# A change to a kernel

A Trainium2 kernel in raw Bass. Each change is traced through the code before it is run; then its result is given, and at the end why.

## The inputs

From the reference program:

~~~python
D_MODEL = 1024
BATCH = 1
SEQ = 512
DEPTH = 2
HALF = D_MODEL // 2
HGRN_HEADS = 4
HGRN_DIM = HALF // HGRN_HEADS
HGRN_CHUNK = 64
FOX_HEADS = 8
FOX_DIM = HALF // FOX_HEADS
LRU_WIDTH = HALF
LRU_BLOCKS = 8
LRU_BLOCK_DIM = LRU_WIDTH // LRU_BLOCKS
LRU_C = 8.0
CONV_WIDTH = 4
SB_HEADS = 8
SB_DIM = HALF // SB_HEADS
Q_BLOCK = 128
D_FF = -(-8 * D_MODEL // (3 * 256)) * 256
N_EVEN = (DEPTH + 1) // 2
N_ODD = DEPTH // 2
ALPHA = (2 * DEPTH) ** 0.25
BETA = (8 * DEPTH) ** -0.25
EVEN_IN = 7 * HALF + FOX_HEADS
ODD_IN = 2 * LRU_WIDTH + 3 * HALF
EPS = 1e-5
MLA_HEADS = 4
MLA_Q_LORA = 384
MLA_KV_LORA = 256
MLA_NOPE_DIM = 128
MLA_ROPE_DIM = 64
MLA_V_DIM = 128
MLA_WIDTH = MLA_HEADS * MLA_V_DIM
ROPE_THETA = 10000.0
MLSTM_HEADS = 4
MLSTM_HEAD_DIM = 64
MLSTM_WIDTH = MLSTM_HEADS * MLSTM_HEAD_DIM
MLSTM_CONV = 5
MLSTM_CHUNK = 64
FNET_GROUPS = 4
FNET_GROUP_DIM = 64
FNET_WIDTH = FNET_GROUPS * FNET_GROUP_DIM
MIX_WIDTH = MLA_WIDTH + MLSTM_WIDTH + FNET_WIDTH
def setup_inputs(seed=0):
    out = dict(first_inputs(seed))
    for name, value in second_inputs(seed + 1).items():
        if name != "x":
            out[name + "_2"] = value
    return out
def setup_inputs(seed=0):
    import zlib
    import numpy as np
    out = dict(_drawn_inputs(seed))
    spreads = {}
    factors = {'ev_fox_bf': 200.0,
     'hgrn_lb': 5.236,
     'ev_hgrn_norm_g': 8.0,
     'od_conv_b': 2.778,
     'od_gate_a_b': 8.0,
     'od_gate_x_b': 8.0,
     'ffn1_norm_2': 4.626,
     'mix_norm_2': 2.941,
     'mla_q_norm_2': 8.0,
     'mla_kv_norm_2': 8.0,
     'mlstm_conv_b_2': 3.094,
     'mlstm_i_bias_2': 8.0,
     'mlstm_head_norm_2': 22.623,
     'mlstm_skip_2': 8.0,
     'fnet_b_2': 14.085,
     'ffn2_norm_2': 6.132,
     'ple_gate_norm_2': 27.598,
     'ple_post_norm_2': 19.202,
     'final_norm_2': 21.867}
    for name, (base, spread) in spreads.items():
        noise = np.random.default_rng([zlib.crc32(name.encode()), seed]).standard_normal(out[name].shape)
        drawn = base * np.exp(spread * noise) if base else spread * noise
        out[name] = __import__('jax').numpy.asarray(drawn.astype(out[name].dtype))
    for name, factor in factors.items():
        out[name] = (out[name] * factor).astype(out[name].dtype)
    return out
~~~

## The kernel

This version passes the check below. Parts that the changes do not touch are left out, as marked.

~~~python
from collections import namedtuple
from contextlib import ExitStack, contextmanager
import numpy as np
import concourse.bass as bass
from concourse import mybir
F32 = mybir.dt.float32
F32R = mybir.dt.float32r
BF16 = mybir.dt.bfloat16
I32 = mybir.dt.int32
ACT = mybir.ActivationFunctionType
ALU = mybir.AluOpType
AX = mybir.AxisListType
P = 128
T = 512
NB = T // P
D = 1024
DT = D // P
HALF_T = 4
# ... lines 19 to 24 left out
HEADS = 8
HD = 64
MLA_HEADS = 4
# ... lines 28 to 64 left out
class WeightStream:
# ... lines 66 to 77 left out
    def fetch(self, sp, S, jobs, start=0):
# ... lines 79 to 94 left out
    def high(self, act, S, off, k, u, size):
# ... lines 96 to 99 left out
        self.nc.scalar.copy(self.hi[:, j % 2, 0:size], self.raw[:, s, 0:size]).then_inc(S.high_ready, 1)
# ... lines 101 to 106 left out
    def first(self, part, eng, S, ready):
# ... lines 108 to 111 left out
    def next(self, part, eng, S, off, k, u, lead=1):
# ... lines 113 to 130 left out
class Input:
# ... lines 132 to 159 left out
    def on_act(self, nc, C, act, S, ring):
# ... lines 161 to 163 left out
        for t in range(self.ready, self.tiles):
# ... lines 165 to 172 left out
            else:
                nc.scalar.copy(hi[:, t, :], self.scaled_tile(ring, t)).then_inc(S.x_high, 1)
# ... lines 175 to 209 left out
class Statistics:
    SEMS = " squared sq_added h_added row_sums stat_step var_ready centred taken stats_done table_in"
    def __init__(self, C, kind, eps, x=None, rstd=None, ahead=False):
# ... lines 213 to 233 left out
    def end_pe(self, nc, C, pe, S, h_done, h_done0, squares, sq_sum, h_sum):
# ... lines 235 to 247 left out
        if layer:
            for t in range(CENTRED, DT):
                nc.tensor.matmul(centred(C, t), C.ident, C.h[:, t, :], start=True, stop=False)
# ... lines 251 to 269 left out
    def end_act(self, nc, C, act, S, jobs=0):
# ... lines 271 to 286 left out
        mm = nc.tensor.matmul(bank[:, :], C.ident_bf, C.con_bf[:, :, :], start=True, stop=True)
# ... lines 288 to 327 left out
    def end_act(self, nc, C, act, S, jobs=0):
# ... lines 329 to 332 left out
def rstd_chain(nc, C, act, S, bank):
    act.wait_ge(S.row_sums, 1)
    nc.scalar.activation(C.rstd[:, :], bank[:, :], ACT.Ln, bias=C.eps[EPS_2]).then_inc(S.logged, 1)
    act.wait_ge(S.logged, 1)
# ... lines 337 to 339 left out
def linear_stage(nc, C, segments, source=None, stats=None, finish=None, side=None):
# ... lines 341 to 355 left out
def linear_block(nc, C, segments, jobs, source, stats, finish, side, ring, squares, sq_sum, h_sum):
    W = C.W
    xhi, xlo = source.into if source and source.into else (C.xhi, C.xlo)
    with stage(nc, LINEAR + (side.SEMS if side else "")) as S, nc.Block() as block:
# ... lines 360 to 368 left out
        def _(pe):
# ... lines 370 to 379 left out
            for g in segments:
# ... lines 381 to 403 left out
                else:
                    if seen_tok:
                        pe.wait_ge(S.evacuated_tok, NB * seen_tok)
                    for i in range(g.jobs):
                        pe.wait_ge(S.low_ready, g.off + i + 1)
                        for b in range(NB):
                            for q in range(g.kt):
# ... lines 411 to 415 left out
                                first, last = kt == 0, kt == g.jobs * g.kt - 1
                                mm = three(nc, out, xs, w, first, last)
# ... lines 418 to 431 left out
        def consume(eng, who, part):
            W.first(part, eng, S, S.high_ready if who == "act" else S.low_ready)
# ... lines 434 to 513 left out
def to_tiles(nc, dst, first=0, tiles=1, scale=1.0, func=ACT.Copy):
    def write(act, S, k, u, t, psum):
        at = first + tiles * u + t + tiles * 4 * k
        return nc.scalar.activation(dst[:, bass.ds(at, 1), :], psum[:, :], func, scale=scale)
    return write
def to_token_rows(nc, dst):
    def write(dve, S, b, psum):
        return nc.vector.tensor_copy(dst[:, b, :], psum)
# ... lines 522 to 544 left out
def ffn_stage(nc, C, keep, scale, source, stats):
# ... lines 546 to 548 left out
    with ExitStack() as ctx:
# ... lines 550 to 553 left out
        with stage(nc, "multiplied high_ready low_ready gate_ready hid_ready hid_high hid_low "
# ... lines 555 to 591 left out
            def _(act):
# ... lines 593 to 597 left out
                def up(k, u):
# ... lines 599 to 605 left out
                    else:
                        act.wait_ge(S.hid_ready, u // 2 + 3 + 2 * k)
                        nc.scalar.copy(hhi[:, bass.ds(u // 2 + 2 * k, 1), :],
# ... lines 609 to 640 left out
            def _(dve):
                dve.sem_inc(S.hid_ready, 2)
                W.first(W.low, dve, S, S.low_ready)
# ... lines 644 to 680 left out
def rms_ffn_stage(nc, C, scale, gain=None, summed=None, after=None, p_dram=None):
# ... lines 682 to 685 left out
    with ExitStack() as ctx:
        hhi = ctx.enter_context(sbuf(nc, "hidden_high", [P, FT, T], F32R))
        hlo = ctx.enter_context(sbuf(nc, "hidden_low", [P, FT, T], F32R))
        with stage(nc, "multiplied high_ready low_ready x_high x_low row_sums table_in logged rstd_in "
# ... lines 690 to 731 left out
            def _(act):
# ... lines 733 to 742 left out
                def up(k, u):
# ... lines 744 to 750 left out
                    else:
                        act.wait_ge(S.hid_ready, u // 2 + 3 + 2 * k)
                        nc.scalar.copy(hhi[:, bass.ds(u // 2 + 2 * k, 1), :],
# ... lines 754 to 817 left out
def second_in_stage(nc, C, L, prj, mv, mix, lat_hi, lat_lo, M, qs, kn, v):
# ... lines 819 to 835 left out
    if True:
        rq = (C.sq_sum[:, :], C.sq_last[:, :])
        with stage(nc, "multiplied high_ready low_ready evacuated evacuated_tok tiled row_sums table_in logged "
# ... lines 839 to 916 left out
            def _(act):
# ... lines 918 to 920 left out
                for j in range(jobs):
                    if j < jobs - 1:
                        W.job(W.high, act, S, j + 2)
                    if j == 0:
                        act.wait_ge(S.row_sums, 2)
                        nc.scalar.activation(C.rstd[:, :], C.bank[6][:, :], ACT.Ln,
                                             bias=C.eps[EPS_2]).then_inc(S.logged, 1)
                        nc.scalar.activation(x_col, C.bank[7][:, 0:NB], ACT.Ln,
                                             bias=C.eps[EPS_2]).then_inc(S.logged, 1)
                        act.wait_ge(S.logged, 2)
# ... lines 931 to 948 left out
                    if j == gates_job + 1:
                        act.wait_ge(S.evacuated, 4 + gates_job + 1)
                        nc.scalar.copy(kr[0:HD, :], prj[0:HD, 11, :]).then_inc(S.k_copied, 1)
                        nc.scalar.copy(kr[HD:P, :], prj[0:HD, 11, :]).then_inc(S.k_copied, 1)
# ... lines 953 to 988 left out
            def _(dve):
# ... lines 990 to 1012 left out
                def convolve(t):
# ... lines 1014 to 1017 left out
                    src, dst = prj[:, 5 + t, :], M.xc[:, t, :]
                    def tap(j):
                        return C.par("m_conv_w", 10 * L + 2 * j + t)
                    chain(nc.vector.tensor_scalar(dst, src, tap(2), C.par("m_conv_b", 2 * L + t), ALU.mult, ALU.add))
                    for n, j in enumerate((0, 1, 3, 4)):
                        s = j - 2
                        o, i = (slice(-s, T), slice(0, T + s)) if s < 0 else (slice(0, T - s), slice(s, T))
                        ins = nc.vector.scalar_tensor_tensor(dst[:, o], src[:, i], tap(j), dst[:, o], ALU.mult,
# ... lines 1026 to 1043 left out
                def sum_halves(g):
                    dve.wait_ge(S.evacuated, 4 + 11 + g)
                    first, second = mix[:, 1 + g, 0:T // 2], mix[:, 1 + g, T // 2:]
                    nc.vector.tensor_tensor(prj[:, 9 + g, 0:T // 2], first, second, ALU.add).then_inc(S.halved, 1)
                    nc.vector.tensor_tensor(prj[:, 9 + g, T // 2:], first, second, ALU.subtract).then_inc(S.halved, 1)
# ... lines 1049 to 1062 left out
                for j in range(jobs):
# ... lines 1064 to 1109 left out
                    if j in n_of:
                        n, tiles = n_of[j], 4 if j == kn_job else 3
                        dst, r = ([kn[:, t, :] for t in range(4)], rq[1]) if j == kn_job else (
                            q_tile[3 * (j - uq):], rq[0])
                        dve.wait_ge(S.lat_rstd, 2)
                        for t in range(tiles):
# ... lines 1116 to 1120 left out
                            nc.vector.tensor_tensor(dst[t], C.bank[(n + t) % 4][:, :], r,
# ... lines 1122 to 1164 left out
                mm = nc.tensor.matmul(C.bank[6][:, :], C.ones_mean, sq[:, t, :], start=t == 0,
                                      stop=t == DT - 1)
            mm.then_inc(S.summed, 1)
def final_norm_stage(nc, C, out):
    with sbuf(nc, "result", [P, DT, T], F32) as res, stage(nc, "scaled stored") as S, \
            nc.Block() as block:
        @block.vector
        def _(dve):
            for t in range(DT):
                nc.vector.scalar_tensor_tensor(res[:, t, :], C.h[:, t, :], C.par("final_norm", t),
                                               C.rstd[:, :], ALU.mult, ALU.mult).then_inc(S.scaled, 1)
        @block.sync
        def _(sp):
            for t in range(0, DT, 2):
                sp.wait_ge(S.scaled, t + 2)
                sp.dma_start(out[:, t:t + 2, :], res[:, t:t + 2, :]).then_inc(S.stored, 16)
# ... lines 1181 to 1188 stand in the diff
        def sb(name, shape):
# ... lines 1190 to 1196 stand in the diff
        inv = sb("inv_total", [P, n_units])
        with stage(nc, "scored top_ready bias_ready exp_done turned turned_used summed_v inv_ready "
                       "normed o_turned o_used" + (side.SEMS if side else "")) as S, nc.Block() as block:
            @block.tensor
            def _(pe):
                for n in range(n_units + 3):
                    if side:
                        side.on_pe(nc, C, pe, S, n)
                    if n < n_units:
                        if n >= 2:
                            pe.wait_ge(S.exp_done, n - 1)
                        scores(pe, C.bank[n % 2], units[n][1], units[n][0],
                               keys(n)).then_inc(S.scored, 1)
                    m = n - 1
                    if 0 <= m < n_units:
                        pe.wait_ge(S.exp_done, m + 1)
                        if m >= 2:
                            pe.wait_ge(S.turned_used, m - 1)
                        for b in range(keys(m) // P):
                            mm = nc.tensor.transpose(C.bank[2 + m % 2][:, b * P:(b + 1) * P],
                                                     probs[:, m % 2, b * P:(b + 1) * P], C.ident)
                        mm.then_inc(S.turned, 1)
                    m = n - 2
                    if 0 <= m < n_units:
                        pe.wait_ge(S.turned_used, m + 1)
                        if m >= 2:
                            pe.wait_ge(S.normed, m - 1)
                        h = units[m][1]
                        nk = keys(m) // P
                        tile = h * width // P * P
                        for b in range(nk):
                            mm = nc.tensor.matmul(C.bank[4 + m % 2][:, 0:P],
                                                  probs_t[:, m % 2, b * P:(b + 1) * P],
                                                  v[:, b, tile:tile + P],
# ... lines 1231 to 1245 stand in the diff
            def _(act):
                for n in range(n_units + 4):
                    if n < n_units:
                        act.wait_ge(S.bias_ready, n + 1)
                        if n >= 2:
                            act.wait_ge(S.turned, n - 1)
                        nc.scalar.activation(probs[:, n % 2, 0:keys(n)], C.bank[n % 2][:, 0:keys(n)],
                                             ACT.Exp, bias=bias[:, n:n + 1], scale=scale,
                                             accum_out=total[:, n:n + 1]).then_inc(S.exp_done, 1)
# ... lines 1255 to 1266 stand in the diff
                    if n < n_units:
                        dve.wait_ge(S.scored, n + 1)
                        nc.vector.tensor_reduce(top[:, n:n + 1], C.bank[n % 2][:, 0:keys(n)], AX.X,
                                                ALU.max).then_inc(S.top_ready, 1)
                        dve.wait_ge(S.top_ready, n + 1)
                        nc.vector.tensor_scalar(bias[:, n:n + 1], top[:, n:n + 1], -scale, None,
                                                ALU.mult).then_inc(S.bias_ready, 1)
                    m = n - 1
                    if 0 <= m < n_units:
                        dve.wait_ge(S.turned, m + 1)
                        if m >= 2:
                            dve.wait_ge(S.summed_v, m - 1)
                        nc.vector.tensor_copy(probs_t[:, m % 2, 0:keys(m)],
# ... lines 1280 to 1286 stand in the diff
                        dve.wait_ge(S.summed_v, m + 1)
# ... lines 1288 to 1294 stand in the diff
                        side.on_dve(nc, C, dve, S, n)
def hgrn_stage(nc, C, prj, kk, va, masks):
    with ExitStack() as ctx:
        def sb(name, shape):
            return ctx.enter_context(sbuf(nc, name, shape, F32))
        NL = LEVELS + 1
        N = HALF_T * NL
        more = sb("level_inputs", [P, NL - 4, T])
        X = [C.ring[:, i, :] if i < 4 else more[:, i - 4, :] for i in range(NL)]
        masked = sb("masked", [P, 3, T])
        eb, qd = C.sq_sum, C.sq_last
        kht = sb("k_to_end_t", [P, NB - 1, P])
        state = sb("state", [P, NB - 1, P])
        norm = C.rstd
        level_mask = [C.ident] + [masks[:, l, :] for l in range(LEVELS)]
        q = [prj[:, h, :] for h in range(HALF_T)]
        b = [prj[:, 4 + h, :] for h in range(HALF_T)]
        g = [prj[:, 8 + h, :] for h in range(HALF_T)]
        k = [kk[:, h, :] for h in range(HALF_T)]
# ... lines 1314 to 1317 left out
        with stage(nc, "table_in diff_ready decay_ready eb_ready k_ready q_ready qd_ready level_done masked_ready "
                       "level_used turned copied state_done state_ready o_done squared var logged rstd_ready "
                       "y_ready") as S, nc.Block() as block:
            @block.scalar
            def _(act):
# ... lines 1323 to 1328 left out
                def rstd(h):
                    act.wait_ge(S.var, h + 1)
                    nc.scalar.activation(norm[:, :], C.bank[4][:, :], ACT.Ln, scale=1.0 / P,
                                         bias=C.eps[EPS]).then_inc(S.logged, 1)
                    act.wait_ge(S.logged, h + 1)
# ... lines 1334 to 1336 left out
                for m in range(N):
# ... lines 1338 to 1341 left out
                    else:
                        first, second = halves(X[i], i)
                        nc.scalar.activation(first, first, ACT.Exp, scale=-1.0).then_inc(S.decay_ready, 1)
                        nc.scalar.activation(second, second, ACT.Exp).then_inc(S.decay_ready, 1)
                    if i == 3:
# ... lines 1347 to 1349 left out
                        nc.scalar.copy(kht[:, :, :], C.bank[4][:, 0:(NB - 1) * P].rearrange(
# ... lines 1351 to 1361 left out
            def _(dve):
# ... lines 1363 to 1441 left out
                normed(HALF_T - 2)
            @block.tensor
            def _(pe):
# ... lines 1445 to 1463 left out
                def variance(h):
                    pe.wait_ge(S.squared, h + 1)
                    pe.wait_ge(S.copied, min(h + 2, HALF_T))
                    nc.tensor.matmul(C.bank[4][:, :], C.ones, norm[:, :], start=True,
                                     stop=True).then_inc(S.var, 1)
                for n in range(N):
# ... lines 1470 to 1482 left out
                    if l == 0:
# ... lines 1484 to 1486 left out
                        if h >= 2:
                            pe.wait_ge(S.logged, h - 1)
                        for c in range(NB - 1):
                            mm = nc.tensor.transpose(C.bank[4][:, c * P:(c + 1) * P], X[0][:, c * P:(c + 1) * P],
                                                     C.ident)
# ... lines 1492 to 1497 left out
                            mm = nc.tensor.matmul(C.bank[5][:, c * P:(c + 1) * P], kht[:, c, :],
                                                  va[:, c, h * P:(h + 1) * P], start=True, stop=True)
                        mm.then_inc(S.state_done, 1)
                    if n >= 2:
                        add_level(n - 2)
                    if h and l == 6:
                        variance(h - 1)
                add_level(N - 2)
                add_level(N - 1)
                keep_warm(nc, C, C.bank[0], 10)
class HgrnEnd:
    SEMS = " squared var logged rstd_ready y_step high low"
    SPLIT = (9, 12, 15, 18)
    def __init__(self, prj):
        self.prj, self.q, self.g = prj, prj[:, HALF_T - 1, :], prj[:, 8 + HALF_T - 1, :]
    def on_act(self, nc, C, act, S, n):
# ... lines 1514 to 1520 stand in the diff
            nc.scalar.activation(norm, norm, ACT.Exp, scale=-0.5).then_inc(S.rstd_ready, 1)
        if n in self.SPLIT:
            t = self.SPLIT.index(n)
            act.wait_ge(S.y_step, 2)
            nc.scalar.copy(C.xhi[:, t, :], self.prj[:, t, :]).then_inc(S.high, 1)
    def on_pe(self, nc, C, pe, S, n):
# ... lines 1527 to 1534 stand in the diff
            dve.wait_ge(S.rstd_ready, 1)
            nc.vector.scalar_tensor_tensor(self.q, C.bank[7][:, :], C.par("hgrn_norm"), C.rstd[:, :], ALU.mult,
                                           ALU.mult).then_inc(S.y_step, 1)
            dve.wait_ge(S.y_step, 1)
            nc.vector.tensor_tensor(self.q, self.q, self.g, ALU.mult).then_inc(S.y_step, 1)
        if n - 1 in self.SPLIT:
            t = self.SPLIT.index(n - 1)
            dve.wait_ge(S.high, t + 1)
            nc.vector.tensor_tensor(C.xlo[:, t, :], self.prj[:, t, :], C.xhi[:, t, :].bitcast(F32),
                                    ALU.subtract).then_inc(S.low, 1)
class DecaySide:
    SEMS = (" masks_in eps_set zeroed warmed set dve_step lb_in lb_exp negated plus f_ready logs_ready scanned biased mag expd logd low "
            "summed fox_high fox_low")
    NEGATED, PLUS, LOGS, SCAN, FOX = 7, 12, 14, 16, 21
    def __init__(self, nc, ctx, work, prj, kk, masks, c_parts):
        self.prj, self.kk, self.masks, self.c_parts = prj, kk, masks, c_parts
        self.lb = work.enter_context(sbuf(nc, "lb", [P, HALF_T], F32))
        self.oml = work.enter_context(sbuf(nc, "one_minus_lb", [P, HALF_T], F32))
        self.lbt = work.enter_context(sbuf(nc, "lb_work", [P, 5, HALF_T], F32))
        self.w = work.enter_context(sbuf(nc, "fox_w", [HEADS, 2, T], F32))
# ... lines 1555 to 1585 left out
    def on_act(self, nc, C, act, S, j):
# ... lines 1587 to 1597 left out
        if j == self.LOGS:
            act.wait_ge(S.f_ready, HALF_T)
            nc.scalar.activation(prj[:, 4:8, :], prj[:, 4:8, :], ACT.Ln).then_inc(S.logs_ready, 1)
        w = self.w[:, 0, :]
        if j == self.FOX + 1:
            act.wait_ge(S.biased, 1)
            nc.scalar.activation(w, prj[0:HEADS, 20, :], ACT.Abs).then_inc(S.mag, 1)
# ... lines 1605 to 1609 left out
        if j == self.FOX + 4:
            act.wait_ge(S.summed, 1)
            act.wait_ge(S.set, 9)
            nc.scalar.copy(self.c_parts[0:HEADS, :], self.w[:, 1, :]).then_inc(S.fox_high, 1)
    def on_dve(self, nc, C, dve, S, j):
# ... lines 1615 to 1636 left out
        if j == 3:
            dve.wait_ge(S.warmed, 1)
            nc.vector.tensor_copy(C.con_bf[:, 0:3, :], C.masks[:, :, :]).then_inc(S.set, 1)
            nc.vector.tensor_copy(C.ident_bf, C.ident).then_inc(S.set, 1)
# ... lines 1641 to 1644 left out
            nc.vector.tensor_copy(C.ident_fox[0:8, :], C.ident[0:8, 0:8]).then_inc(S.set, 1)
            nc.vector.tensor_copy(C.ident_fox[64:72, :], C.ident[0:8, 0:8]).then_inc(S.set, 1)
            nc.vector.tensor_copy(C.ident_parts[0:8, :], C.ident[0:8, 0:8]).then_inc(S.set, 1)
            nc.vector.tensor_copy(C.ident_parts[32:40, :], C.ident[0:8, 0:8]).then_inc(S.set, 1)
        if j == self.NEGATED + 1:
            dve.wait_ge(S.negated, 1)
            for h in range(HALF_T):
                chain(nc.vector.tensor_scalar(kk[:, h, :], kk[:, h, :], oml[:, h:h + 1], None, ALU.mult))
        if j == self.PLUS + 1:
            dve.wait_ge(S.plus, 1)
            for h in range(HALF_T):
# ... lines 1656 to 1658 left out
        if self.SCAN <= j < self.SCAN + HALF_T:
# ... lines 1660 to 1663 left out
        f, c = prj[0:HEADS, 20, :], self.w[:, 1, :]
        if j == self.FOX:
            dve.wait_ge(S.evacuated, 4 + 21)
            nc.vector.tensor_scalar(f, f, C.par("fox_bf")[0:HEADS, :], None, ALU.add).then_inc(S.biased, 1)
# ... lines 1668 to 1674 left out
        if j == self.FOX + 5:
            dve.wait_ge(S.fox_high, 1)
            nc.vector.tensor_tensor(self.c_parts[64:72, :], c, self.c_parts[0:HEADS, :].bitcast(F32),
                                    ALU.subtract).then_inc(S.fox_low, 1)
def even_layer(nc, C):
    with ExitStack() as ctx:
        def sb(name, shape):
            return ctx.enter_context(sbuf(nc, name, shape, F32))
# ... lines 1683 to 1685 left out
        kk = sb("hgrn_k", [P, HALF_T, T])
# ... lines 1687 to 1698 left out
        def scores(pe, bank, h, qb, keys):
            r, t = slice(HD * (h % 2), HD * (h % 2) + HD), h // 2
            nc.tensor.matmul(bank[:, 0:keys], C.pick_fox(h), c_parts[:, 0:keys], start=True, stop=False)
            nc.tensor.matmul(bank[:, qb * P:keys], C.ident_bf, C.mask_after, start=False, stop=False)
            return nc.tensor.matmul(bank[:, 0:keys], prj[r, 12 + t, qb * P:(qb + 1) * P],
                                    prj[r, 16 + t, 0:keys], start=False, stop=True)
        softmax_attention_stage(nc, C, HEADS, HD, scores, vb, prj, 4, True, 1.0, HgrnEnd(prj))
        linear_stage(nc, C, [feature(DT, residual(nc, C, ALPHA, 1.0), "dve")],
                     source=Input("plain", prj, DT, ready=4), stats=Statistics(C, "layer", EPS, ahead=True))
class LruSide:
# ... lines 1709 to 1711 left out
    def __init__(self, nc, ctx, prj, gates):
        def sb(name, shape):
            return ctx.enter_context(sbuf(nc, name, shape, F32))
        self.prj, self.gates = prj, gates
        self.wg = sb("gate_weights", [P, 8, P])
        self.xc = sb("x_conv", [P, HALF_T, T])
        self.rr = sb("r_gate", [P, HALF_T, T])
        self.ii = sb("i_gate", [P, HALF_T, T])
        self.aa = sb("a_decay", [P, HALF_T, T])
        self.lam = sb("lam_work", [P, 6, HALF_T])
# ... lines 1722 to 1730 left out
    def on_pe(self, nc, C, pe, S, j):
        t = j - self.GATES
        if 0 <= t < HALF_T:
# ... lines 1734 to 1745 left out
    def on_act(self, nc, C, act, S, j):
# ... lines 1747 to 1752 left out
        if 0 <= t < HALF_T:
# ... lines 1754 to 1759 left out
        if j == self.RATIO:
            act.wait_ge(S.r_ready, HALF_T)
            act.wait_ge(S.rate_ready, 1)
            for t in range(HALF_T):
# ... lines 1764 to 1776 left out
    def on_dve(self, nc, C, dve, S, j):
# ... lines 1778 to 1783 left out
        if 0 <= t < HALF_T:
# ... lines 1785 to 1812 left out
        if 0 <= t < HALF_T:
# ... lines 1814 to 1820 left out
        if 0 <= t < HALF_T:
# ... lines 1822 to 1832 left out
def stick_breaking_stage(nc, C, prj, v):
    widths = [T - b * P for b in range(NB)]
    at = [sum(widths[:b]) for b in range(NB)]
# ... lines 1836 to 1838 left out
    with ExitStack() as ctx:
        def sb(name, shape, dtype=F32):
            return ctx.enter_context(sbuf(nc, name, shape, dtype))
# ... lines 1842 to 1846 left out
        with stage(nc, "minus_set z_done mag_ready exp_done log_done soft_ready sp_masked high_ready "
# ... lines 1848 to 1851 left out
            def _(pe):
                def z(h):
# ... lines 1854 to 1856 left out
                    for i, a, n, blocks in pieces:
                        for b in blocks:
                            col = place[b][1]
                            mm = nc.tensor.matmul(bank(h, i)[:, col:col + widths[b]],
                                                  prj[r, 12 + t, b * P:(b + 1) * P], prj[r, 8 + t, b * P:],
                                                  start=b == blocks[0], stop=True, skip_group_check=True)
                        mm.then_inc(S.z_done, 1)
                def less_r(h):
                    for m, (i, a, n, blocks) in enumerate(pieces):
                        pe.wait_ge(S.low_ready, 3 * h + m + 1)
                        for b in blocks:
# ... lines 1868 to 1892 left out
                for h in range(HEADS):
# ... lines 1894 to 1896 left out
                    if h + 2 < HEADS:
                        z(h + 2)
                keep_warm(nc, C, C.bank[0], 4)
                weigh(HEADS - 1)
            @block.scalar
            def _(act):
                load_table(nc, LN_EXP_TABLE)
                nc.scalar.copy(minus[:, 0, :], C.minus_from).then_inc(S.minus_set, 1)
                nc.scalar.copy(minus[:, 1, :], C.minus_ones).then_inc(S.minus_set, 1)
                def exp_term(h):
                    if h >= 2:
                        act.wait_ge(S.low_ready, 3 * (h - 1))
                    for m, (i, a, n, blocks) in enumerate(pieces):
# ... lines 1910 to 1912 left out
                    for m, (i, a, n, blocks) in enumerate(pieces):
# ... lines 1914 to 1916 left out
                def log_term(h):
                    for m, (i, a, n, blocks) in enumerate(pieces):
# ... lines 1919 to 1923 left out
                for h in range(HEADS):
                    if h + 1 < HEADS:
                        exp_term(h + 1)
                        log_term(h + 1)
                    for m, (i, a, n, blocks) in enumerate(pieces):
# ... lines 1929 to 1935 left out
            def _(dve):
# ... lines 1937 to 1941 left out
                def split(t):
                    if t >= HALF_T:
                        dve.wait_ge(S.o_copied, 2 * (t - HALF_T) + 2)
# ... lines 1945 to 1949 left out
                for h in range(HEADS):
                    for m, (i, a, n, blocks) in enumerate(pieces):
# ... lines 1952 to 1957 left out
                    for m, (i, a, n, blocks) in enumerate(pieces):
                        dve.wait_ge(S.sp_masked, NB * h + (2, 3, 4)[m])
                        nc.vector.tensor_copy(hi[:, a:a + n], soft[:, h % 2, a:a + n]).then_inc(S.high_ready, 1)
                    for m, (i, a, n, blocks) in enumerate(pieces):
# ... lines 1962 to 1968 left out
                copy_out(HEADS - 2)
                copy_out(HEADS - 1)
            @block.gpsimd
            def _(pool):
                for h in range(HEADS):
                    for m, (i, a, n, blocks) in enumerate(pieces):
                        pool.wait_ge(S.soft_ready, 3 * h + m + 1)
                        for b in blocks:
# ... lines 1977 to 1981 left out
        def sb(name, shape):
            return ctx.enter_context(sbuf(nc, name, shape, F32))
# ... lines 1984 to 2013 left out
        at = slice(b % 2 * 2 * P, (b % 2 + 1) * 2 * P)
# ... lines 2015 to 2021 left out
def mla_stage(nc, C, L, M, prj, mix, qs, kn, v):
    G = 2 * ML_HEADS
    scale = (P + HD) ** -0.5
    units = [(qb, h) for qb in range(NB) for h in range(MLA_HEADS)]
    N = len(units)
    probs, probs_t, o_rows = C.sq, prj[:, 0:2, :], prj[:, 5:7, :]
# ... lines 2028 to 2035 left out
    with ExitStack() as ctx:
        top, bias, total, inv = (ctx.enter_context(sbuf(nc, name, [P, N], F32))
                                 for name in ("top", "exp_bias", "total", "inv_total"))
        with stage(nc, "scored top_ready bias_ready exp_done turned turned_used summed_v inv_ready normed o_turned "
                       "o_used maps_in k_maps_in parts_zero ga_high gm_high ga_split gm_split channels_done z_copied "
# ... lines 2041 to 2043 left out
            def _(sp):
                first = 8 + 8 * L
                sp.dma_start(sw_q, C.small_dram[:, first:first + 4, :]).then_inc(S.maps_in, 16)
                sp.wait_ge(S.gm_split, 1)
                sp.dma_start(sw_k, C.small_dram[:, first + 4:first + 6, :]).then_inc(S.k_maps_in, 16)
# ... lines 2049 to 2053 left out
            def _(pe):
# ... lines 2055 to 2065 left out
                def task(k):
# ... lines 2067 to 2083 left out
                    elif k == COLS:
                        for d in range(2):
                            for b in range(NB):
                                mm = nc.tensor.transpose(bank[:, (d * NB + b) * G:(d * NB + b + 1) * G],
                                                         M.fsum[:, d, b * P:(b + 1) * P], C.ident[0:G, 0:G])
# ... lines 2089 to 2095 left out
                for n in range(N + 3):
                    if n < N:
                        qb, h = units[n]
                        r = slice(HD * (h % 2), HD * (h % 2) + HD)
                        at = slice(qb * P, (qb + 1) * P)
# ... lines 2101 to 2107 left out
                    if 0 <= m < N:
# ... lines 2109 to 2111 left out
                        for b in range(NB):
                            mm = nc.tensor.transpose(C.bank[2 + m % 2][:, b * P:(b + 1) * P],
                                                     probs[:, m % 2, b * P:(b + 1) * P], C.ident)
                        mm.then_inc(S.turned, 1)
                    m = n - 2
                    if 0 <= m < N:
# ... lines 2118 to 2120 left out
                        h = units[m][1]
# ... lines 2122 to 2127 left out
                    if m >= 0 and units[m][1] == MLA_HEADS - 1:
                        qb = units[m][0]
                        pe.wait_ge(S.normed, m + 1)
                        if qb:
                            pe.wait_ge(S.o_used, qb)
                        for f in range(HALF_T):
                            mm = nc.tensor.transpose(C.bank[6][:, f * P:(f + 1) * P],
                                                     o_rows[:, qb % 2, f * P:(f + 1) * P], C.ident)
                        mm.then_inc(S.o_turned, 1)
# ... lines 2137 to 2140 left out
            def _(act):
                def task(k):
# ... lines 2143 to 2147 left out
                    if K <= k < COLS:
                        act.wait_ge(S.mapped, ML_HEADS + k - K + 1)
                        for i in range(2):
                            nc.scalar.copy(M.k_pair[0:HD, 2 * (k - K) + i, :],
# ... lines 2152 to 2156 left out
                for n in range(N + 4):
# ... lines 2158 to 2164 left out
                    if n < 2:
                        act.wait_ge(S.parts_zero, n + 1)
                        dst, src, done = ((gm_parts, M.gm, S.gm_high) if n else (ga_parts, M.ga, S.ga_high))
                        nc.scalar.copy(dst[0:G, :, :], src).then_inc(done, 1)
                    task(n - 2)
                    m = n - 4
                    if m >= 0 and units[m][1] == MLA_HEADS - 1:
                        qb = units[m][0]
                        act.wait_ge(S.o_turned, qb + 1)
                        nc.scalar.copy(mix[:, 0:HALF_T, qb * P:(qb + 1) * P],
                                       C.bank[6][:, :].rearrange("p (f q) -> p f q", q=P)).then_inc(S.o_used, 1)
            @block.vector
            def _(dve):
# ... lines 2178 to 2199 left out
                for n in range(N + 2):
# ... lines 2201 to 2228 left out
                    if 0 <= m < N:
                        qb, h = units[m]
# ... lines 2231 to 2234 left out
                        if qb >= 2:
                            dve.wait_ge(S.o_turned, qb - 1)
                        nc.vector.tensor_scalar(o_rows[:, qb % 2, h * P:(h + 1) * P],
# ... lines 2238 to 2240 left out
def mlstm_stage(nc, C, L, M, prj, mix):
# ... lines 2242 to 2254 left out
    with ExitStack() as ctx:
# ... lines 2256 to 2258 left out
        with stage(nc, "v_set v_copied products gated exp_done weighted block_used num_out den_in den_step "
                       "den_max h_step h_ready dft_in positions_done y_copied y_done out_done") as S, nc.Block() as block:
            @block.sync
            def _(sp):
                first = 14 + 8 * L
                sp.dma_start(dft[:, :, :, :], C.dft_dram).then_inc(S.dft_in, 16)
                sp.dma_start(fw, C.small_dram[:, first:first + 2, :]).then_inc(S.dft_in, 16)
# ... lines 2266 to 2332 left out
            def _(act):
# ... lines 2334 to 2338 left out
                def fnet(s):
                    for g in (1, 0):
                        if s == Y[g]:
                            act.wait_ge(S.positions_done, 2 - g)
                            nc.scalar.copy(y[g][:, :].rearrange("p (m two) -> p two m", two=2),
# ... lines 2344 to 2367 left out
            def _(dve):
# ... lines 2369 to 2388 left out
                for i, (dst, src) in enumerate(zip(M.by_parity(v), M.v_in)):
                    half = slice(HD, P) if i else slice(0, HD)
                    nc.vector.tensor_copy(dst[:, :, :, half], src).then_inc(S.v_copied, 1)
# ... lines 2392 to 2409 left out
def second_out_stage(nc, C, L, prj, mix, M):
# ... lines 2411 to 2414 left out
    after = Handover(rms(C, "ffn2_norm", L))
# ... lines 2416 to 2418 left out
    with ExitStack() as ctx:
        hi = ctx.enter_context(sbuf(nc, "mix_high", [P, DT, T], F32R))
        lo = ctx.enter_context(sbuf(nc, "mix_low", [P, DT, T], F32R))
        with stage(nc, "multiplied high_ready low_ready tiled x_high x_low num_out den_in den_step h_step h_ready "
                       "sq_ready var table_in logged rstd_ready skipped y_step residual_done squared sq_added "
# ... lines 2424 to 2433 left out
            def _(pe):
                pe.sem_inc(S.multiplied, 2)
                keep_warm(nc, C, C.bank[0], 9)
                for j in range(DT):
                    pe.wait_ge(S.low_ready, j + 1)
                    if j == 6:
                        pe.wait_ge(S.logged, 2)
# ... lines 2441 to 2469 left out
            def _(act):
                def high(k):
                    nc.scalar.copy(hi[:, k, :], mix[:, k, :]).then_inc(S.x_high, 1)
# ... lines 2473 to 2485 left out
                for j in range(jobs):
# ... lines 2487 to 2490 left out
                    if j == 4:
                        for p in range(2):
                            act.wait_ge(S.var, p + 1)
                            nc.scalar.activation(rs[:, p, :], C.bank[6 + p][:, :], ACT.Ln,
                                                 bias=C.eps[EPS_2]).then_inc(S.logged, 1)
                        for p in range(2):
                            act.wait_ge(S.logged, p + 1)
                            nc.scalar.activation(rs[:, p, :], rs[:, p, :], ACT.Exp, scale=-0.5).then_inc(S.rstd_ready, 1)
                    if j == 6:
                        for t in range(2):
                            act.wait_ge(S.y_step, 3 * t + 3)
# ... lines 2502 to 2517 left out
            def _(dve):
# ... lines 2519 to 2537 left out
                def gated(t):
                    dve.wait_ge(S.rstd_ready, t + 1)
                    dve.wait_ge(S.sq_ready, t + 1)
                    nc.vector.scalar_tensor_tensor(num[:, 0, t, :], num[:, 0, t, :],
                                                   C.par("head_norm", 2 * L + t), rs[:, t, :], ALU.mult,
                                                   ALU.mult).then_inc(S.y_step, 1)
                    dve.wait_ge(S.y_step, 3 * t + 1)
                    nc.vector.tensor_tensor(num[:, 0, t, :], num[:, 0, t, :], xc[:, t, :],
                                            ALU.add).then_inc(S.y_step, 1)
                    dve.wait_ge(S.y_step, 3 * t + 2)
                    nc.vector.tensor_tensor(mix[:, 4 + t, :], num[:, 0, t, :], prj[:, 7 + t, :],
                                            ALU.mult).then_inc(S.y_step, 1)
# ... lines 2550 to 2575 left out
                for t in range(2):
                    dve.wait_ge(S.y_step, 3 * t + 3)
# ... lines 2578 to 2590 left out
def ple_stage(nc, C, L, last):
    W = C.W
    after = Handover(None)
# ... lines 2594 to 2596 left out
    with ExitStack() as ctx:
        def sb(name, shape, dtype=F32):
            return ctx.enter_context(sbuf(nc, name, shape, dtype))
# ... lines 2600 to 2603 left out
        with stage(nc, "multiplied high_ready low_ready p_high p_low e_even e_odd gate_out row_sums table_in logged rstd_in "
# ... lines 2605 to 2641 left out
            def _(act):
                def square_e(t):
                    act.wait_ge(S.e_odd if t % 2 else S.e_even, t // 2 + 1)
                    if t == DT - 1:
                        dst = e_last[:, :]
                    else:
                        dst = e_sq[:, t % 4, :]
                        if t >= 4:
                            act.wait_ge(S.e_added, max(1, t - 4))
                    nc.scalar.activation(dst, e[:, t, :], ACT.Square).then_inc(S.e_squared, 1)
# ... lines 2652 to 2656 left out
                for t in range(2):
                    nc.scalar.copy(p_hi[:, t, :], p_raw[:, t, :]).then_inc(S.p_high, 1)
                W.job(W.high, act, S, 1)
                nc.scalar.activation(C.spare[:, 1:2], C.eps[EPS], ACT.Ln).then_inc(S.table_in, 1)
                for j in range(jobs):
                    if j < jobs - 1:
                        W.job(W.high, act, S, j + 2)
                    if j < DT:
                        if j % 2:
                            act.wait_ge(S.multiplied, j + 3)
                            nc.scalar.copy(e[:, j, :], C.bank[j % 4][:, :]).then_inc(S.e_odd, 1)
                        square_e(j)
                    else:
                        t = j - DT
                        if t == 0:
                            act.wait_ge(S.row_sums, 1)
                            nc.scalar.activation(C.rstd[:, :], C.bank[6][:, :], ACT.Ln,
                                                 bias=C.eps[EPS_2]).then_inc(S.logged, 1)
                            act.wait_ge(S.row_sums, 2)
                            nc.scalar.activation(rstd_e[:, :], C.bank[7][:, :], ACT.Ln,
                                                 bias=C.eps[EPS_2]).then_inc(S.logged, 1)
                            act.wait_ge(S.logged, 2)
# ... lines 2679 to 2746 left out
def second_layer(nc, C, L):
    rms_ffn_stage(nc, C, 0.5, gain=rms(C, "ffn1_norm", L), summed=None if L else 6,
                  after=Handover(rms(C, "mix_norm", L)))
    with ExitStack() as ctx:
        def sb(name, shape, dtype=F32):
            return ctx.enter_context(sbuf(nc, name, shape, dtype))
# ... lines 2753 to 2755 left out
        with ExitStack() as inner:
# ... lines 2757 to 2760 left out
            M = Mlstm(C, prj, mv, mix, lat_hi, lat_lo, z_more, cols)
            with ExitStack() as heads:
                qs, kn, v = (heads.enter_context(sbuf(nc, name, shape, F32)) for name, shape in (
                    ("mla_q", [P, HALF_T, T]), ("mla_k", [P, HALF_T, T]), ("mla_v", [P, NB, T])))
# ... lines 2765 to 2768 left out
    rms_ffn_stage(nc, C, 0.5, summed=SUM_BANK, after=Handover(rms(C, "ple_gate_norm", L)), p_dram=C.p_dram[L, :, :, :])
    ple_stage(nc, C, L, L == 1)
def layer_norm(C, layer, which):
    at = 16 * layer + 8 * which
# ... lines 2773 to 2776 left out
def program(nc, x, stream, params, consts, small, dft, levels, p, pos, out, sizes, param_at, const_at):
    STALE.clear()
    with ExitStack() as ctx:
        C = Core()
        C.bank = [ctx.enter_context(nc.psum_tensor(f"bank{i}", [P, T], F32)) for i in range(8)]
        C.h = ctx.enter_context(sbuf(nc, "h", [P, DT, T], F32))
# ... lines 2783 to 2785 left out
        C.spare = ctx.enter_context(sbuf(nc, "spare", [P, 2], F32))
        C.eps = {EPS: eps[:, 0:1], EPS_2: eps[:, 1:2]}
        C.small_dram, C.dft_dram, C.level_dram, C.p_dram, C.pos_dram = small, dft, levels, p, pos
        C.par = lambda name, at=0, n=1: par[:, param_at[name] + at:param_at[name] + at + n]
        def const(name, n=P):
            return con[:, const_at[name]:const_at[name] + n]
        C.ident, C.ones, C.minus_ones = const("ident"), const("ones"), const("minus_ones")
        C.ones_mean = const("ones_mean")
        C.minus_from, C.keep_before, C.rotate = const("minus_from"), const("keep_before"), const("rotate")
        C.dft_channels = const("dft_channels", 2 * P)
        C.ones_row = C.ones[0:8, 0:1].to_broadcast([8, T])
        con_bf = ctx.enter_context(sbuf(nc, "consts_bf", [P, 4, P], BF16))
        C.mask_after, C.mask_under, C.mask_upto, C.ident_bf = (con_bf[:, n, :] for n in range(4))
        ident_parts = ctx.enter_context(sbuf(nc, "ident_parts", [40, 8], F32R))
        C.ident_fox = ctx.enter_context(sbuf(nc, "ident_fox", [72, 8], F32R))
        C.rstd_col = ctx.enter_context(sbuf(nc, "rstd_columns", [P, 2 * NB], F32))
        C.pick_fox = lambda h: C.ident_fox[:, h:h + 1].to_broadcast([72, P])
        C.pick_parts = lambda h: ident_parts[:, h:h + 1].to_broadcast([40, P])
        C.head_mean = const("head_mean")
        C.W = WeightStream(nc, ctx, stream, sizes)
        C.xhi = ctx.enter_context(sbuf(nc, "x_high", [P, DT, T], F32R))
        C.xlo = ctx.enter_context(sbuf(nc, "x_low", [P, DT, T], F32R))
        C.rstd = ctx.enter_context(sbuf(nc, "rstd", [P, T], F32))
        C.sq = ctx.enter_context(sbuf(nc, "sq_sum_and_last", [P, 2, T], F32))
        C.sq_sum, C.sq_last = C.sq[:, 0, :], C.sq[:, 1, :]
        C.ring = ctx.enter_context(sbuf(nc, "hidden_and_gated", [P, 4, T], F32))
        C.p_in = ctx.enter_context(nc.semaphore("p_in"))
        first_block = ctx.enter_context(ExitStack())
        C.mean = first_block.enter_context(sbuf(nc, "mean", [P, T], F32))
        C.masks = first_block.enter_context(sbuf(nc, "masks", [P, 3, P], F32))
        C.con_bf, C.ident_parts = con_bf, ident_parts
        C.x_in = [ctx.enter_context(nc.semaphore(f"x_in{t}")) for t in range(DT)]
        C.consts_in = ctx.enter_context(nc.semaphore("consts_in"))
        C.x_dram, C.params_dram, C.consts_dram, C.par_all, C.con_all, C.eps_all = x, params, consts, par, con, eps
# ... lines 2820 to 2826 left out
        C.cos = ctx.enter_context(sbuf(nc, "rope_cos", [P, T], F32))
        C.sin = ctx.enter_context(sbuf(nc, "rope_sin", [P, T], F32))
# ... lines 2829 to 2843 left out
def wide(w, at, width=P):
    out = np.zeros((w[0].shape[0], width), w[0].dtype)
# ... lines 2846 to 2853 left out
    both = [j for pair in zip(feature_jobs(gate), feature_jobs(up)) for j in pair]
    return both + feature_jobs(down, kt_job=DOWN)
def pack_stream(i):
# ... lines 2857 to 2859 left out
    q, f, v, g, qb, kb, vb = cut
    jobs = []
    for a in (q, f, g, qb, kb, wide([w[:, 7 * H:]], [0])):
# ... lines 2863 to 2914 left out
    at, n = {}, 0
    for name, a in parts:
        at[name] = n
        n += a.shape[1]
    return np.ascontiguousarray(np.concatenate([a for _, a in parts], axis=1)), at
def constants():
    r, c = np.mgrid[0:P, 0:P]
    one = np.ones((P, P))
    parts = [("ident", r == c), ("ones", one), ("ones_mean", one / D),
# ... lines 2924 to 2948 left out
    con, at = join([(n, np.asarray(a, np.float32)) for n, a in parts])
# ... lines 2950 to 2991 left out
~~~

## The check

Each version is built for the chip and then run in the instruction-level simulator with its race detector on. The run must end, and the outputs must be finite and agree with the reference within bounds. A version can fail by a data race, a semaphore race, a deadlock, NaN or inf, wrong values, a read of memory that it has not written, or a refusal by the build. The simulator fills memory that was never written with NaN and refuses most reads of bytes that still belong to an earlier tile. The race detector takes semaphore waits and drains, with what follows from them, as order. Queue order serves between TensorE's matmuls and transposes, except in the row-tile case below; on another engine it does not order a compute instruction's write after an earlier compute instruction's read, whatever the distance. It also counts as data races, when nothing orders them, two engines on one PSUM bank and 32-partition quadrant, reads included; two matmuls from different row tiles of one tiling mode into one bank and quadrant; and two Pool instructions in which different Q7 cores both read or both write the same 16 partitions, the cores being counted from each operand's start partition. A wait on an engine's compute instruction covers its earlier compute instructions. Most reads of SBUF or PSUM bytes last written under another tensor's name are refused, padding included.

## Change 1, to the kernel above

~~~diff
--- before.py
+++ after.py
@@ -1181,8 +1181,11 @@
             sp.wait_ge(S.stored, 16 * DT // 2)
 def softmax_attention_stage(nc, C, heads, width, scores, v, dst, dst0, causal, scale, side=None):
     blocks = range(NB - 1, -1, -1) if causal else range(NB)
-    units = [(qb, h) for qb in blocks for h in range(heads)]
+    per = P // width
+    units = [(qb, h) for first in range(0, heads, per) for qb in blocks for h in range(first, first + per)]
     n_units = len(units)
+    def turned_bank(i):
+        return C.bank[7 if i >= 2 and i % 2 == 0 else 6]
     def keys(n):
         return (units[n][0] + 1) * P if causal else T
     with ExitStack() as ctx:
@@ -1190,7 +1193,7 @@
             return ctx.enter_context(sbuf(nc, name, shape, F32))
         probs = sb("probs", [P, 2, T])
         probs_t = sb("probs_t", [P, 2, T])
-        o_rows = sb("o_rows", [P, 2, HALF_T * P])
+        o_rows = sb("o_rows", [P, 2, P])
         top = sb("top", [P, n_units])
         bias = sb("exp_bias", [P, n_units])
         total = sb("total", [P, n_units])
@@ -1231,15 +1234,13 @@
                                                   start=b == 0, stop=b == nk - 1)
                         mm.then_inc(S.summed_v, 1)
                     m = n - 3
-                    if m >= 0 and units[m][1] == heads - 1:
-                        i = m // heads
+                    if m >= 0 and m % per == per - 1:
+                        i = m // per
                         pe.wait_ge(S.normed, m + 1)
-                        if i >= 2:
-                            pe.wait_ge(S.o_used, i - 1)
-                        for f in range(HALF_T):
-                            mm = nc.tensor.transpose(C.bank[6 + i % 2][:, f * P:(f + 1) * P],
-                                                     o_rows[:, i % 2, f * P:(f + 1) * P], C.ident)
-                        mm.then_inc(S.o_turned, 1)
+                        if i:
+                            pe.wait_ge(S.o_used, max(1, i - 1))
+                        nc.tensor.transpose(turned_bank(i)[:, 0:P], o_rows[:, i % 2, :], C.ident
+                                            ).then_inc(S.o_turned, 1)
                     if n >= n_units:
                         keep_warm(nc, C, C.bank[0], (2, 2, 6)[n - n_units])
             @block.scalar
@@ -1255,12 +1256,11 @@
                     if side:
                         side.on_act(nc, C, act, S, n)
                     m = n - 4
-                    if m >= 0 and units[m][1] == heads - 1:
-                        qb, i = units[m][0], m // heads
+                    if m >= 0 and m % per == per - 1:
+                        (qb, h), i = units[m], m // per
                         act.wait_ge(S.o_turned, i + 1)
-                        nc.scalar.copy(dst[:, dst0:dst0 + HALF_T, qb * P:(qb + 1) * P],
-                                       C.bank[6 + i % 2][:, :].rearrange("p (f q) -> p f q", q=P)
-                                       ).then_inc(S.o_used, 1)
+                        nc.scalar.copy(dst[:, dst0 + h // per, qb * P:(qb + 1) * P],
+                                       turned_bank(i)[:, 0:P]).then_inc(S.o_used, 1)
             @block.vector
             def _(dve):
                 for n in range(n_units + 2):
@@ -1280,7 +1280,7 @@
                                               C.bank[2 + m % 2][:, 0:keys(m)]).then_inc(S.turned_used, 1)
                     m = n - 2
                     if 0 <= m < n_units:
-                        i, h = m // heads, units[m][1]
+                        i, h = m // per, units[m][1]
                         dve.wait_ge(S.exp_done, m + 1)
                         nc.vector.reciprocal(inv[:, m:m + 1], total[:, m:m + 1]).then_inc(S.inv_ready, 1)
                         dve.wait_ge(S.inv_ready, m + 1)
@@ -1288,7 +1288,7 @@
                         at = h * width % P
                         if i >= 2:
                             dve.wait_ge(S.o_turned, i - 1)
-                        nc.vector.tensor_scalar(o_rows[:, i % 2, h * width:(h + 1) * width],
+                        nc.vector.tensor_scalar(o_rows[:, i % 2, at:at + width],
                                                 C.bank[4 + m % 2][:, at:at + width], inv[:, m:m + 1], None,
                                                 ALU.mult).then_inc(S.normed, 1)
                     if side:
@@ -1514,7 +1514,7 @@
         norm = C.rstd[:, :]
         if n == 1:
             nc.scalar.activation(norm, C.bank[7][:, :], ACT.Square).then_inc(S.squared, 1)
-        if n == 4:
+        if n == 3:
             act.wait_ge(S.var, 1)
             nc.scalar.activation(norm, C.bank[6][:, :], ACT.Ln, scale=1.0 / P, bias=C.eps[EPS]).then_inc(S.logged, 1)
             act.wait_ge(S.logged, 1)
@@ -1527,8 +1527,9 @@
         if n == 3:
             pe.wait_ge(S.squared, 1)
             nc.tensor.matmul(C.bank[6][:, :], C.ones, C.rstd[:, :], start=True, stop=True).then_inc(S.var, 1)
-        if n == HEADS + 2:
+        if n == 4:
             pe.wait_ge(S.logged, 1)
+        if n == 8:
             pe.wait_ge(S.y_step, 1)
     def on_dve(self, nc, C, dve, S, n):
         if n == 6:
~~~

### Trace

1. The diff, hunk by hunk.
- `per = P // width` = 2; `units` reordered; `turned_bank(i)` picks bank 6 or 7.
- `o_rows` shrinks to `[P, 2, P]`.
- PE: one transpose per pair, wait `o_used >= max(1, i - 1)`.
- ACT: copy into `dst[:, dst0 + h // per, qb block]` per pair; `dst` is `prj`, `dst0` is 4.
- DVE: `i = m // per`; writes `o_rows[:, i % 2, at:at + width]`.
- `HgrnEnd.on_act`: Ln and Exp move from n=4 to n=3.
- `HgrnEnd.on_pe`: `logged` wait at n=4, `y_step` wait at n=8.

2. Numbers. Units: m=0,1 are (3,0),(3,1); m=2,3 are (2,0),(2,1); m=6,7 are (0,0),(0,1); m=8 is (3,2); m=31 is (0,7). There are 32 units and 16 groups. The transpose of group i has m=2i+1, so it stands at PE n=2i+4. Its copy stands at ACT n=2i+5. Banks: i=0 and i=1 use bank 6, i=2 uses 7, i=3 uses 6, i=4 uses 7, i=15 uses 6.

3. Values. `at = h * width % P` is 0 for even h and 64 for odd h, so the two units of a group fill columns 0:128 of one `o_rows` slot before the transpose reads it. The transposed rows are features of heads 2t and 2t+1, copied to tile 4+t. Tiles 4 to 7 each receive qb=3,2,1,0, which covers all 512 columns. `scores` reads tiles 12 to 19, and the side uses tiles 0 to 3 and 11, so tiles 4 to 7 collide with neither. Operands are SBUF to PSUM on PE and PSUM to SBUF on ACT, fp32, 128 by 128, all legal.

4. `o_rows` slots. Does DVE overwrite a slot still being read? `dve.wait_ge(S.o_turned, i - 1)` for i=2 needs transpose 0, the reader of slot 0; for i=15 it needs 14 increments, that is transpose 13, the reader of slot 1. The read side is `pe.wait_ge(S.normed, m + 1)`. Both directions hold.

5. Turned banks against the ACT copies. Required `o_used` is the previous user of the bank plus one:
- i=1 (bank 6, after i=0) needs 1, waits max(1,0)=1.
- i=2 (bank 7) has no earlier copy there.
- i=3 (bank 6, after i=1) needs 2, waits 2.
- i=4 (bank 7, after i=2) needs 3, waits 3.
- i=15 (after i=13) needs 14, waits 14.
Each copy waits `o_turned >= i + 1`. These match throughout.

6. Bank 6 and the side. PE n=3 writes bank 6 by the variance matmul; ACT n=3 reads it by Ln after `act.wait_ge(S.var, 1)`. The first transpose into bank 6 is at PE n=4, and `side.on_pe` at the top of that trip does `pe.wait_ge(S.logged, 1)`. The Ln read is therefore complete. ACT's Ln write of `norm` follows the matmul's read through `var`, and the Square through `squared` then `var`.

7. Does moving Ln to n=3 deadlock? ACT n=3 first waits `bias_ready >= 4`, which needs DVE n=3 and `scored >= 4` from PE n=3. PE n=3 begins with `squared >= 1`, given at ACT n=1. PE n=4 then waits for `logged`. ACT n=3 needs `turned >= 2` (PE n=2) and `bias_ready >= 4`; DVE reaches n=3 after n=2, needing `turned >= 2` and `summed_v >= 1`, both from PE n=2. Nothing ACT n=3 needs lies in PE n=4. Inside PE n=3, `exp_done >= 3` comes from ACT n=2, and `turned_used >= 2` from DVE n=2. No cycle forms here.

8. Bank 7 and the side. Readers: Square on ACT at n=1, and `scalar_tensor_tensor` on DVE at n=6 with `.then_inc(S.y_step, 1)`. The first transpose into bank 7 is i=2 at PE n=8, behind `pe.wait_ge(S.y_step, 1)` at the top of n=8. The Square is covered by `squared` at PE n=3. DVE n=6 needs `scored >= 7`, `turned >= 6`, `summed_v >= 5`, all from PE n=6, and for m=4 (i=2) `o_turned >= 1` from PE n=4. `rstd_ready` comes at ACT n=3. The DVE read against the ACT Square is ordered through `rstd_ready`. ACT's first copy from bank 7 at n=9 waits `o_turned >= 3`, which follows `y_step`. This access is ordered and reachable.

9. Cycles around the new, more frequent waits. Transpose i=1 at PE n=6 needs `normed >= 4` (DVE n=5) and `o_used >= 1` (ACT n=5). ACT n=5 needs `bias_ready >= 6` (DVE n=5, after `scored >= 6` at PE n=5), `turned >= 4` (PE n=4) and `o_turned >= 1` (PE n=4). DVE n=5 needs `turned >= 5` and `summed_v >= 4`, both PE n=5. Middle trip, i=7 at PE n=18: `normed >= 16` (DVE n=17), `o_used >= 6` (copy 5, ACT n=15). DVE for group i runs at n=2i+2 and needs transpose i-2 at PE n=2i, which is earlier. Last trip: i=15 at PE n=34, within `range(n_units + 3)`; `normed >= 32` at DVE n=33; copy at ACT n=35, within `range(n_units + 4)`. All waits point backward.

10. The SPLIT steps at ACT n=9,12,15,18 wait `y_step >= 2`, given at DVE n=6; DVE n=10 waits `high >= 1` from ACT n=9, which needs only DVE n=9 and PE n=8. These touch `prj` tiles 0 to 3, `xhi` and `xlo`, apart from the new copies.

11. Score banks under the new key order. `keys(n)` now varies 512,512,384,384,256,256,128,128 and repeats. Does a shorter or longer unit read unwritten bytes? Exp, the max, the transposes and the `probs_t` copy all use `0:keys` of their own unit, each written in that unit. `scores` opens with `start=True` over `0:keys`, the value matmuls with `start=b == 0`. Scores n waits `exp_done >= n - 1`; that Exp waited on `bias_ready`, which follows the DVE max of the same bank.

12. Row tiles. The last score matmul uses rows 0:64 for even h and 64:128 for odd h. With h parity equal to n parity, the last score matmuls in bank n % 2 always have the same row tile, so two row tiles of one tiling mode never meet in one score bank.

13. Semaphores. `o_turned` has PE as its only incrementer and `o_used` ACT, each reaching 16. `logged`, `var` and `y_step` each have one engine. `y_step >= 1` on PE is met by the first DVE increment, since the second instruction waits for it. Earlier writes of tiles 4 to 7 belong to an earlier stage; the body of `stage` and `keep_warm` is left out.

14. Weighing. No step found an unordered access, a cycle, an unwritten read or a misplaced value. The riskiest new accesses are the transpose into bank 6 at n=4, closed by `pe.wait_ge(S.logged, 1)`, the reuse of bank 6 at i=1, closed by `max(1, i - 1)`, and the transpose into bank 7 at n=8, closed by `pe.wait_ge(S.y_step, 1)`. The version is expected to pass.

Verdict before the run: it passes the check (chance of passing: 91 in 100).

### Result

The version passed the check. It also gave the right result on a Trainium2 chip.

## Why change 1 passed

A near version failed with a data race:

~~~text
PsumBankConflict: PSUM bank conflict (core 0): DVE READ(bank4) and the earlier PE WRITE(bank4) both use PSUM bank 4, partitions 0-31, and nothing orders them: the earlier instruction is PE instruction #1083 and engine DVE is only synchronized with PE instructions through #1082.
Prior Instruction I-2371 :  PE Matmult wait:S[normed_2300]>=2 out=[dt.float32@bank4_set+256:[[512, 128], [1, 128]]] in=[dt.float32@consts_51_set:[[1280, 128], [1, 128]], dt.float32@o_rows_2287_set:[[256, 128], [1, 128]]] start_tensor_calc=True stop_tensor_calc=True is_transpose=True tile_size=(128, 128) tile_position=(0, 0)  update:S[o_turned_2301]++1
[cut]
~~~

From that version to this one:

~~~diff
--- before.py
+++ after.py
@@ -1185,4 +1185,6 @@
     units = [(qb, h) for first in range(0, heads, per) for qb in blocks for h in range(first, first + per)]
     n_units = len(units)
+    def turned_bank(i):
+        return C.bank[7 if i >= 2 and i % 2 == 0 else 6]
     def keys(n):
         return (units[n][0] + 1) * P if causal else T
@@ -1236,8 +1238,8 @@
                         i = m // per
                         pe.wait_ge(S.normed, m + 1)
-                        if i >= 2:
-                            pe.wait_ge(S.o_used, i - 1)
-                        nc.tensor.transpose(C.bank[4 + i % 2][:, 2 * P:3 * P], o_rows[:, i % 2, :],
-                                            C.ident).then_inc(S.o_turned, 1)
+                        if i:
+                            pe.wait_ge(S.o_used, max(1, i - 1))
+                        nc.tensor.transpose(turned_bank(i)[:, 0:P], o_rows[:, i % 2, :], C.ident
+                                            ).then_inc(S.o_turned, 1)
                     if n >= n_units:
                         keep_warm(nc, C, C.bank[0], (2, 2, 6)[n - n_units])
@@ -1259,5 +1261,5 @@
                         act.wait_ge(S.o_turned, i + 1)
                         nc.scalar.copy(dst[:, dst0 + h // per, qb * P:(qb + 1) * P],
-                                       C.bank[4 + i % 2][:, 2 * P:3 * P]).then_inc(S.o_used, 1)
+                                       turned_bank(i)[:, 0:P]).then_inc(S.o_used, 1)
             @block.vector
             def _(dve):
@@ -1513,5 +1515,5 @@
         if n == 1:
             nc.scalar.activation(norm, C.bank[7][:, :], ACT.Square).then_inc(S.squared, 1)
-        if n == 4:
+        if n == 3:
             act.wait_ge(S.var, 1)
             nc.scalar.activation(norm, C.bank[6][:, :], ACT.Ln, scale=1.0 / P, bias=C.eps[EPS]).then_inc(S.logged, 1)
@@ -1526,4 +1528,8 @@
             pe.wait_ge(S.squared, 1)
             nc.tensor.matmul(C.bank[6][:, :], C.ones, C.rstd[:, :], start=True, stop=True).then_inc(S.var, 1)
+        if n == 4:
+            pe.wait_ge(S.logged, 1)
+        if n == 8:
+            pe.wait_ge(S.y_step, 1)
     def on_dve(self, nc, C, dve, S, n):
         if n == 6:
~~~

The riskiest choice is the PSUM bank that takes the per-pair output transpose. The rule comes from the Trainium skill, "PSUM — Partial Sum Buffer": two engines on one bank and quadrant collide even at disjoint columns.

The near version wrote `C.bank[4 + i % 2][:, 2 * P:3 * P]`. I-2371 waits `normed >= 2` and writes bank 4 at offset 256, so it is group 0, at PE n=4. The DVE reader is likely `tensor_scalar` on `C.bank[4 + m % 2][:, at:at + width]` for m=2. It waits `summed_v >= 3`, raised by the value matmul issued just before that transpose, and for i=1 it has no `o_turned` wait. This fits "synchronized through #1082" against #1083.

`turned_bank(i)` moves the output to banks 6 and 7, away from DVE's normalising reads. Those banks are shared with `HgrnEnd`. `pe.wait_ge(S.logged, 1)` at n=4 puts the first bank 6 transpose after the Ln read, which moved to n=3 so that the wait can be met. `pe.wait_ge(S.y_step, 1)` at n=8 puts group 2 after DVE's bank 7 read. Groups 0 and 1 both use bank 6, and `max(1, i - 1)` orders them. Removing any of these waits was not run.

The trace in hindsight. Steps 5, 6 and 8 decided it: the `o_used` counts per bank, `logged` before bank 6 and `y_step` before bank 7. Step 3 is true but incomplete in "the side uses tiles 0 to 3 and 11 … tiles 4 to 7 collide with neither", which covers `scores` and the side only: `even_layer` also passes `vb`, whose definition is left out, so clearance against `vb` was not shown by printed lines. Step 13 rested on the left-out bodies of `stage` and `keep_warm`; the pass settles both doubts for this run. The trace never stated why banks 4 and 5 were unfit for the transpose, which the near version's conflict shows.

To carry over. When a PE output moves to another PSUM bank, list every other engine's access to that whole bank and quadrant, side tasks included, and find for each a wait or an explicit drain, or what follows from them, that orders it with that very PE instruction; free columns in the bank do not separate the accesses.
